# A change to a kernel

A Trainium2 kernel in Tile. Each change is traced through the code before it is run; then its result is given, and at the end why.

## The inputs

From the reference program:

~~~python
D_MODEL = 1024
BATCH = 1
SEQ = 1024
DEPTH = 2
DIFF_HEADS = 4
DIFF_QK_DIM = 32
DIFF_V_DIM = 2 * DIFF_QK_DIM
ATTN_BLOCK = 128
DIL_HEADS = 6
DIL_HEAD_DIM = 64
DIL_PATTERNS = ((128, 1), (512, 4), (2048, 16))
DIL_BLOCK = 128
SSD_HEADS = 6
SSD_HEAD_DIM = 64
SSD_GROUPS = 2
SSD_HEADS_PER_GROUP = SSD_HEADS // SSD_GROUPS
SSD_STATE = 128
SSD_CONV = 4
SSD_CHUNK = 128
SSD_INNER = SSD_HEADS * SSD_HEAD_DIM
SSD_XBC = SSD_INNER + 2 * SSD_GROUPS * SSD_STATE
DIFF_WIDTH = DIFF_HEADS * DIFF_V_DIM
DIL_WIDTH = DIL_HEADS * DIL_HEAD_DIM
MIX_WIDTH = DIFF_WIDTH + DIL_WIDTH + SSD_INNER
IN_SIZES = (DIFF_HEADS * 2 * DIFF_QK_DIM, DIFF_HEADS * 2 * DIFF_QK_DIM, DIFF_WIDTH,
            DIL_WIDTH, DIL_WIDTH, DIL_WIDTH,
            SSD_INNER, SSD_XBC, SSD_HEADS)
IN_WIDTH = sum(IN_SIZES)
IN_OFFSETS = tuple(sum(IN_SIZES[:i + 1]) for i in range(len(IN_SIZES) - 1))
D_FF = 2816
FFN_CONV = 3
ROPE_THETA = 10000.0
NORM_EPS = 1e-6
_drawn_inputs = setup_inputs
def setup_inputs(seed: int = 0) -> dict:
    key = jax.random.key(seed)
    ks = jax.random.split(key, 24)
    f32 = jnp.float32
    def gain(k, n):
        return 1.0 + 0.01 * jax.random.normal(k, (DEPTH, n), f32)
    dt0 = jnp.exp(jax.random.uniform(ks[8], (DEPTH, SSD_HEADS), f32,
                                     math.log(0.001), math.log(0.1)))
    return {
        "x": jax.random.normal(ks[0], (BATCH, SEQ, D_MODEL), f32),
        "pre_mix_norm": gain(ks[1], D_MODEL),
        "w_in": jax.random.normal(ks[2], (DEPTH, D_MODEL, IN_WIDTH), f32) * D_MODEL ** -0.5,
        "diff_lambda": 0.1 * jax.random.normal(ks[3], (DEPTH, 4, DIFF_QK_DIM), f32),
        "diff_head_norm": gain(ks[4], DIFF_V_DIM),
        "ssd_conv_w": jax.random.normal(ks[5], (DEPTH, SSD_CONV, SSD_XBC), f32) * SSD_CONV ** -0.5,
        "ssd_conv_b": 0.01 * jax.random.normal(ks[6], (DEPTH, SSD_XBC), f32),
        "ssd_dt_bias": dt0 + jnp.log(-jnp.expm1(-dt0)),
        "ssd_A_log": jnp.log(jax.random.uniform(ks[9], (DEPTH, SSD_HEADS), f32, 1.0, 16.0)),
        "ssd_D": 1.0 + 0.1 * jax.random.normal(ks[10], (DEPTH, SSD_HEADS), f32),
        "ssd_norm": gain(ks[11], SSD_INNER),
        "w_out": jax.random.normal(ks[12], (DEPTH, MIX_WIDTH, D_MODEL), f32) * MIX_WIDTH ** -0.5,
        "post_mix_norm": gain(ks[13], D_MODEL),
        "pre_ffn_norm": gain(ks[14], D_MODEL),
        "ffn_up": jax.random.normal(ks[15], (DEPTH, D_MODEL, 2 * D_FF), f32) * D_MODEL ** -0.5,
        "ffn_conv_w": jax.random.normal(ks[16], (DEPTH, FFN_CONV, 2 * D_FF), f32) * FFN_CONV ** -0.5,
        "ffn_conv_b": 0.01 * jax.random.normal(ks[17], (DEPTH, 2 * D_FF), f32),
        "ffn_down": jax.random.normal(ks[18], (DEPTH, D_FF, D_MODEL), f32) * D_FF ** -0.5,
        "post_ffn_norm": gain(ks[19], D_MODEL),
    }
def setup_inputs(seed=0):
    import zlib
    import numpy as np
    out = dict(_drawn_inputs(seed))
    spreads = {}
    factors = {'pre_mix_norm': 3.067,
     'diff_head_norm': 25.078,
     'ssd_conv_b': 4.012,
     'ssd_norm': 15.916,
     'post_mix_norm': 4.786,
     'pre_ffn_norm': 4.646,
     'ffn_conv_b': 4.694,
     'post_ffn_norm': 20.382,
     'ssd_D': 4.628}
    for name, (base, spread) in spreads.items():
        noise = np.random.default_rng([zlib.crc32(name.encode()), seed]).standard_normal(out[name].shape)
        drawn = base * np.exp(spread * noise) if base else spread * noise
        out[name] = __import__('jax').numpy.asarray(drawn.astype(out[name].dtype))
    for name, factor in factors.items():
        out[name] = (out[name] * factor).astype(out[name].dtype)
    return out
~~~

## The kernel

This version passes the check below. Parts that the changes do not touch are left out, as marked.

~~~python
import math
from contextlib import ExitStack
from itertools import chain
import numpy as np
import concourse.bass as bass
import concourse.tile as tile
from concourse import mybir
from concourse._compat import with_exitstack
F32 = mybir.dt.float32
F32R = mybir.dt.float32r
AF = mybir.ActivationFunctionType
ALU = mybir.AluOpType
AX = mybir.AxisListType
PSUM = bass.MemoryType.PSUM
DRAM = bass.MemoryType.DRAM
NL = 2
S = 1024
DM = 1024
KT = 8
H = 512
NFF = 22
GROUPS = [(0, 5), (5, 5), (10, 4), (14, 4), (18, 4)]
EPS = 1e-6
FIRST = 6
def weave(dense, nd, mixer, nm):
    done = 0
    for i, _ in enumerate(dense):
        want = min(nm, (i + 1) * nm // nd)
        while done < want:
            next(mixer, None)
            done += 1
    while done < nm:
        next(mixer, None)
        done += 1
IN_ORDER = (
# ... lines 36 to 39 left out
IN_IDX = {n: i for i, n in enumerate(IN_ORDER)}
# ... lines 41 to 67 left out
C_GPRE, C_GFFN, C_GOUT = 0, 8, 16
C_SSD = 24
C_D = C_SSD + 35
C_FFN = C_D + 3
C_TOT = C_FFN + 176
K_ID, K_TRI, K_GT, K_ONE, K_SEL, K_MD, K_ML = 0, 128, 256, 384, 512, 640, 640 + 1024
K_TOT = 640 + 2048
@with_exitstack
def body(ctx, tc, x_in, win, wdt, wout, wup, wdn, cst, gains, dtb, alog, lamp, kst, rope, out):
    nc = tc.nc
    P = 128
    cp = ctx.enter_context(tc.tile_pool(name="cp", bufs=1))
    sp = ctx.enter_context(tc.tile_pool(name="sp", bufs=2))
    ps = ctx.enter_context(tc.tile_pool(name="ps", bufs=2, space=PSUM))
    dp = ctx.enter_context(tc.tile_pool(name="dp", bufs=2, space=DRAM))
    V, A, G, T_, Y = nc.vector, nc.scalar, nc.gpsimd, nc.tensor, nc.sync
    kc = cp.tile([P, K_TOT], F32, name="kc")
    Y.dma_start(kc[:], kst)
    ident = kc[:, K_ID:K_ID + P]
    tri = kc[:, K_TRI:K_TRI + P]
    gts = kc[:, K_GT:K_GT + P]
    ones = kc[:, K_ONE:K_ONE + P]
    sel = kc[:, K_SEL:K_SEL + 8]
    mhalf = kc[:, K_SEL + 8:K_SEL + 16]
    epst = kc[:, K_SEL + 16:K_SEL + 17]
    mdiff = kc[:, K_MD:K_MD + 1024]
    mdil = kc[:, K_ML:K_ML + 1024]
    def acc():
        return ps.tile([P, H], F32, tag="acc", bufs=3, name="acc")
    def big():
        return ps.tile([P, 1024], F32, tag="big", bufs=1, name="big")
    def tr():
        return ps.tile([P, H], F32, tag="tr", bufs=2, name="tr")
    def t2(tag="t2", bufs=4, dt=F32, n=H):
        return sp.tile([P, n], dt, tag=tag, bufs=bufs, name=tag)
    def t4():
        return sp.tile([P, 1024], F32, tag="t4", bufs=3, name="t4")
    def tiny(n=4):
        return sp.tile([P, 8], F32, tag="tiny", bufs=24, name="tiny")
    def fr(ap):
        return ap.bitcast(F32)
    def rstd(ssq, n, scale, eps):
        m = sp.tile([P, 8], F32, tag="rs_m", bufs=4, name="rs_m")
        r = sp.tile([P, 8], F32, tag="rs_r", bufs=4, name="rs_r")
        q = sp.tile([P, 8], F32, tag="rs_q", bufs=4, name="rs_q")
        G.tensor_scalar(m[:, :n], ssq, scale, eps, op0=ALU.mult, op1=ALU.add)
        G.tensor_tensor(r[:, :n], m[:, :n], mhalf[:, :n], op=ALU.pow)
        G.tensor_tensor(q[:, :n], r[:, :n], r[:, :n], op=ALU.mult)
        G.tensor_tensor(q[:, :n], q[:, :n], m[:, :n], op=ALU.mult)
        G.tensor_scalar(q[:, :n], q[:, :n], -0.5, 1.5, op0=ALU.mult, op1=ALU.add)
        G.tensor_tensor(r[:, :n], r[:, :n], q[:, :n], op=ALU.mult)
        return r
    XD = [[dp.tile([P, DM], F32, tag=f"x{t}", name=f"xd{t}") for t in range(8)] for _ in range(1)]
    xsrc = [x_in[t] for t in range(8)]
    def wsplit(src, nk):
        raw = sp.tile([P, KT * P], F32, tag="wr", bufs=2, name="wr")
        Y.dma_start(raw[:, :nk * P], src)
        hi = sp.tile([P, KT * P], F32R, tag="wh", bufs=2, name="wh")
        lo = sp.tile([P, KT * P], F32R, tag="wl", bufs=2, name="wl")
        G.tensor_scalar(hi[:, :nk * P], raw[:, :nk * P], 1.0, 0.0, op0=ALU.mult, op1=ALU.add)
        V.tensor_tensor(lo[:, :nk * P], raw[:, :nk * P], fr(hi[:, :nk * P]), op=ALU.subtract)
        return hi, lo
    def mm3(a, hi, lo, rhs, nk):
        for k in range(nk):
            xh, xl = rhs[k]
            w = slice(k * P, (k + 1) * P)
            T_.matmul(a[:], hi[:, w], xh, start=(k == 0), stop=False)
            T_.matmul(a[:], hi[:, w], xl, start=False, stop=False)
            T_.matmul(a[:], lo[:, w], xh, start=False, stop=(k == nk - 1))
    def act_pair():
        return (sp.tile([P, KT, H], F32R, tag="act", bufs=4, name="ah"),
                sp.tile([P, KT, H], F32R, tag="act", bufs=4, name="al"))
    def rhs_of(pair):
        return [(pair[0][:, k], pair[1][:, k]) for k in range(KT)]
    def load_gain(l, i):
        g = sp.tile([P, DM], F32, tag="gb", bufs=2, name="gb")
        Y.dma_start(g[:], gains[l, i])
        return g
    def pre_tile(t, xt, gb, pair):
        i = t % 4
        r = t4()
        ssq = tiny()
        A.activation(r[:], xt[:], AF.Square, accum_out=ssq[:, 0:1])
        rs = rstd(ssq[:, 0:1], 1, 1.0 / DM, EPS)
        V.scalar_tensor_tensor(r[:], xt[:], rs[:, 0:1], gb[:], op0=ALU.mult, op1=ALU.mult)
        hi, lo = pair
        tk = slice(i * P, (i + 1) * P)
        for q in range(2):
            p = tr()
            for k in range(4):
                c = q * 4 + k
                T_.transpose(p[:, k * P:(k + 1) * P], r[:, c * P:(c + 1) * P], ident)
            d = slice(q * 4, q * 4 + 4)
            pv = p[:].rearrange("p (k t) -> p k t", k=4)
            A.activation(hi[:, d, tk], pv, AF.Copy)
            V.tensor_tensor(lo[:, d, tk], pv, fr(hi[:, d, tk]), op=ALU.subtract)
    def pre(T, gb, pair):
        for i in range(4):
            t = 4 * T + i
            xt = t4()
            Y.dma_start(xt[:], xsrc[t])
            pre_tile(t, xt, gb, pair)
            yield
    def post(T, fT, gb, last, gb2=None, pair=None):
        for i in range(4):
            t = 4 * T + i
            p = big()
            for k in range(KT):
                T_.transpose(p[:, k * P:(k + 1) * P], fT[:, k, i * P:(i + 1) * P], ident)
            xt = t4()
            Y.dma_start(xt[:], xsrc[t])
            r = t4()
            ssq = tiny()
            A.activation(r[:], p[:], AF.Square, accum_out=ssq[:, 0:1])
            rs = rstd(ssq[:, 0:1], 1, 1.0 / DM, EPS)
            V.scalar_tensor_tensor(r[:], p[:], rs[:, 0:1], gb[:], op0=ALU.mult, op1=ALU.mult)
            V.tensor_tensor(xt[:], xt[:], r[:], op=ALU.add)
            if last:
                Y.dma_start(out[t], xt[:])
            else:
                xd = dp.tile([P, DM], F32, tag=f"x{t}", name=f"xd{t}")
                Y.dma_start(xd[:], xt[:])
                xsrc[t] = xd[:]
            if pair is not None:
                pre_tile(t, xt, gb2, pair)
            yield
    def run(*gens):
        for g in gens:
            for _ in g:
                pass
    for l in range(NL):
        lam_init = 0.8 - 0.6 * math.exp(-0.3 * l)
        cs = sp.tile([P, C_TOT], F32, tag="cs", bufs=1, name="cs")
        Y.dma_start(cs[:], cst[l])
        sw = cs[:, C_SSD:C_SSD + 35].rearrange("p (j c) -> p j c", j=7)
        fw = cs[:, C_FFN:C_FFN + 176].rearrange("p (j c) -> p j c", j=44)
        V.tensor_scalar(cs[:, C_SSD:C_SSD + 35], cs[:, C_SSD:C_SSD + 35], 0.5, None, op0=ALU.mult)
        V.tensor_scalar(cs[:, C_FFN:C_FFN + 88], cs[:, C_FFN:C_FFN + 88], 0.5, None, op0=ALU.mult)
        V.tensor_scalar(cs[:, C_GOUT:C_GOUT + 2], cs[:, C_GOUT:C_GOUT + 2], 1.0 - lam_init, None, op0=ALU.mult)
        dD = sp.tile([P, 3, P], F32, tag="dD", bufs=1, name="dD")
        for j in range(3):
            V.tensor_scalar(dD[:, j], ident, cs[:, C_D + j:C_D + j + 1], None, op0=ALU.mult)
        sm = sp.tile([P, 256], F32, tag="sm", bufs=1, name="sm")
        Y.dma_start(sm[:, 0:24], dtb[l])
        Y.dma_start(sm[:, 24:48], alog[l])
        Y.dma_start(sm[:, 48:176], lamp[l])
        nA = sp.tile([P, 24], F32, tag="nA", bufs=1, name="nA")
        A.activation(nA[:], sm[:, 24:48], AF.Exp)
        V.tensor_scalar(nA[:], nA[:], -1.0, None, op0=ALU.mult)
        lt = sp.tile([P, 72], F32, tag="lt", bufs=1, name="lt")
# ... lines 218 to 224 left out
        wd = sp.tile([P, KT, 12], F32R, tag="wd", bufs=1, name="wd")
        wdr = sp.tile([P, KT, 6], F32, tag="wdr", bufs=1, name="wdr")
# ... lines 227 to 229 left out
        def dt_(shape, tag):
            return dp.tile(shape, F32, tag=tag, name=tag)
        DQ = [dt_([8, 64, H], f"DQ{T}") for T in range(2)]
        DK = [dt_([8, 64, H], f"DK{T}") for T in range(2)]
        LQ = [dt_([4, P, H], f"LQ{T}") for T in range(2)]
        LK = [dt_([4, P, H], f"LK{T}") for T in range(2)]
        MX = [dt_([4, P, H], f"MX{T}") for T in range(2)]
        VD = [[dt_([P, 4, P], f"VD{j}_{T}") for T in range(2)] for j in range(5)]
        CX = [dt_([4, P, 10, P], f"CX{T}") for T in range(2)]
        MT = [[dt_([P, H], f"MT{j}_{T}") for T in range(2)] for j in range(8)]
        hT = [None, None]
        cstate = sp.tile([P, 7, 4], F32, tag="cst", bufs=1, name="cstate")
        ustate = sp.tile([P, 44, 2], F32, tag="ust", bufs=1, name="ustate")
        ropeT = {}
        def tables(T, kind):
            c = t2("g", 14)
            s = t2("g", 14)
            Y.dma_start(c[:], rope[2 * kind, :, T * H:(T + 1) * H])
            Y.dma_start(s[:], rope[2 * kind + 1, :, T * H:(T + 1) * H])
            return c, s
        pend = {}
        def conv(a, u, taps, w, state, T):
            n = taps - 1
            A.activation(u[:], a[:], AF.Identity, scale=w[:, n:n + 1], bias=w[:, taps:taps + 1])
            for d in range(1, taps):
                V.scalar_tensor_tensor(u[:, d:], a[:, :H - d], w[:, n - d:n - d + 1], u[:, d:],
                                       op0=ALU.mult, op1=ALU.add)
            if T == 0:
                V.tensor_copy(state, a[:, H - n:H])
            else:
                for d in range(1, taps):
                    V.scalar_tensor_tensor(u[:, 0:d], state[:, n - d:n], w[:, n - d:n - d + 1], u[:, 0:d],
                                           op0=ALU.mult, op1=ALU.add)
        def in_evac(name, T, a):
# ... lines 264 to 289 left out
            else:
# ... lines 291 to 315 left out
                for i, tl in enumerate(tiles):
                    if kind[0] == "d":
                        D = (DQ if kind == "dq" else DK)[T]
                        Y.dma_start(D[:, i * 16:(i + 1) * 16, :], fr(tl[:]))
                    else:
                        D = {"lq": LQ, "lk": LK, "mx": MX}[kind][T]
                        Y.dma_start(D[:, i * 32:(i + 1) * 32, :], fr(tl[:]))
        def in_unit(name, Ts):
            hi, lo = wsplit(win[l, IN_IDX[name]], KT)
            for T in Ts:
                a = acc()
                mm3(a, hi, lo, rhs_of(hT[T]), KT)
                in_evac(name, T, a)
        dtv = [None, None]
        def dt_unit(T):
            a = acc()
            r = rhs_of(hT[T])
            for k in range(KT):
                T_.matmul(a[:12], wd[:, k, :], r[k][0], start=(k == 0), stop=False)
                T_.matmul(a[:6], wd[:, k, 0:6], r[k][1], start=False, stop=(k == KT - 1))
            d = t2("cv", 4)
            A.activation(d[:12], a[:12], AF.Copy)
            p = tr()
            for c in range(4):
                T_.matmul(p[:, c * 6:c * 6 + 6], d[:12, c * P:(c + 1) * P], sel[:12, 0:6], start=(c == 0), stop=(c == 3))
            w = sp.tile([P, 8, 24], F32, tag="dtw", bufs=1, name="dtw")
            v = sp.tile([P, 24 * 5], F32, tag=f"dtv{T}", bufs=1, name="dtv")
            b = [w[:, i] for i in range(8)]
            V.tensor_tensor(b[0], p[:, 0:24], sm[:, 0:24], op=ALU.add)
            V.tensor_scalar(b[1], b[0], -1.0, None, op0=ALU.mult)
            V.tensor_tensor(b[1], b[0], b[1], op=ALU.min)
            A.activation(b[1], b[1], AF.Exp)
            V.tensor_scalar(b[2], b[1], 2.0, None, op0=ALU.add)
            V.reciprocal(b[2], b[2])
            V.tensor_tensor(b[1], b[1], b[2], op=ALU.mult)
            V.tensor_tensor(b[2], b[1], b[1], op=ALU.mult)
            V.tensor_scalar(b[3], b[2], 1.0 / 17, None, op0=ALU.mult)
            for c in (15, 13, 11, 9, 7, 5, 3):
                V.scalar_tensor_tensor(b[3], b[3], 1.0 / c, b[2], op0=ALU.add, op1=ALU.mult)
            V.scalar_tensor_tensor(b[3], b[3], 1.0, b[1], op0=ALU.add, op1=ALU.mult)
            V.tensor_scalar(b[0], b[0], 0.0, None, op0=ALU.max)
            V.scalar_tensor_tensor(v[:, 0:24], b[3], 2.0, b[0], op0=ALU.mult, op1=ALU.add)
            V.tensor_tensor(v[:, 24:48], v[:, 0:24], nA[:], op=ALU.mult)
            p = tr()
            for i, m in enumerate((tri, gts, ones)):
                T_.matmul(p[:, i * 24:(i + 1) * 24], m, v[:, 24:48], start=(i == 0), stop=(i == 2))
            A.activation(v[:, 48:120], p[:, 0:72], AF.Exp)
            dtv[T] = v
        prev = [None]
        def ssd(T):
            v = dtv[T]
            def col(kind, c):
                return v[:, kind * 24 + c * 6:kind * 24 + c * 6 + 6]
            def b6(ap, n):
                return ap.unsqueeze(2).to_broadcast([P, 6, n])
            for c in range(4):
                cxa = sp.tile([P, 8, P], F32, tag="K", bufs=4, name="cxa")
                cxz = sp.tile([P, 4, P], F32, tag="Q", bufs=3, name="cxz")
                Y.dma_start(cxa[:, 0:7], CX[T][c, :, 0:7])
                Y.dma_start(cxz[:, 0:3], CX[T][c, :, 7:10])
                cx = cxa
                at = t2("P", 4, n=1024)
                G.tensor_tensor(at[:, :768].rearrange("p (h s) -> p h s", h=6),
                                tri.unsqueeze(1).to_broadcast([P, 6, P]), b6(col(1, c), P), op=ALU.mult)
                tx = tr()
                for j in range(3):
                    T_.transpose(tx[:, j * P:(j + 1) * P], cx[:, j], ident)
                xdt = sp.tile([P, 2, 512], F32, tag="PT", bufs=2, name="xdt")
                V.tensor_tensor(xdt[:, 0, :384].rearrange("p (h d) -> p h d", h=6),
                                tx[:, :384].rearrange("p (h d) -> p h d", h=6), b6(col(0, c), 64), op=ALU.mult)
                G.tensor_tensor(xdt[:, 1, :384].rearrange("p (h d) -> p h d", h=6),
                                xdt[:, 0, :384].rearrange("p (h d) -> p h d", h=6), b6(col(3, c), 64), op=ALU.mult)
                tb = tr()
                for g in range(2):
                    T_.transpose(tb[:, g * P:(g + 1) * P], cx[:, 3 + g], ident)
                for g in range(2):
                    T_.matmul(tb[:, 256 + g * P:256 + (g + 1) * P], cx[:, 3 + g], cx[:, 5 + g], start=True, stop=True)
                bn = sp.tile([P, 4, 256], F32, tag="vv", bufs=1, name="bn")
                A.activation(bn[:, 0], tb[:, 0:256], AF.Copy)
                V.tensor_tensor(bn[:, 1].rearrange("p (g s) -> p g s", g=2),
                                tb[:, 256:512].rearrange("p (g s) -> p g s", g=2),
                                tri.unsqueeze(1).to_broadcast([P, 2, P]), op=ALU.mult)
                sg = big()
                T_.matmul(sg[:, 0:512], gts, at[:, 0:512], start=True, stop=True)
                T_.matmul(sg[:, 512:768], gts, at[:, 512:768], start=True, stop=True)
                yield
                L = t2("P", 4, n=1024)
                A.activation(L[:, :768], sg[:, :768], AF.Exp)
                V.tensor_tensor(L[:, :768].rearrange("p (g h s) -> p g h s", g=2, h=3),
                                L[:, :768].rearrange("p (g h s) -> p g h s", g=2, h=3),
                                bn[:, 1].rearrange("p (g s) -> p g s", g=2).unsqueeze(2).to_broadcast([P, 2, 3, P]),
                                op=ALU.mult)
                zt = tr()
                for j in range(3):
                    T_.transpose(zt[:, j * P:(j + 1) * P], cxz[:, j], ident)
                first = T == 0 and c == 0
                y = sp.tile([P, 384], F32, tag="y", bufs=2, name="y")
                if not first:
                    yo = tr()
                    for g in range(2):
                        T_.matmul(yo[:, g * 192:(g + 1) * 192], cx[:, 5 + g], prev[0][:, g * 192:(g + 1) * 192],
                                  start=(g == 0), stop=(g == 1))
                    V.tensor_tensor(y[:].rearrange("p (h d) -> p h d", h=6),
                                    yo[:, :384].rearrange("p (h d) -> p h d", h=6), b6(col(2, c), 64), op=ALU.mult)
                yield
                yd = tr()
                for j in range(3):
                    T_.matmul(yd[:, j * P:(j + 1) * P], cx[:, j], dD[:, j], start=(j == 0), stop=False)
                for h in range(6):
                    T_.matmul(yd[:, h * 64:(h + 1) * 64], L[:, h * P:(h + 1) * P], xdt[:, 0, h * 64:(h + 1) * 64],
                              start=False, stop=(h == 5))
                if first:
                    A.activation(y[:], yd[:, :384], AF.Copy)
                else:
                    V.tensor_tensor(y[:], yd[:, :384], y[:], op=ALU.add)
                V.tensor_tensor(y[:], zt[:, :384], y[:], op=ALU.mult)
                st = tr()
                for g in range(2):
                    T_.matmul(st[:, g * 192:(g + 1) * 192], bn[:, 0, g * P:(g + 1) * P], xdt[:, 1, g * 192:(g + 1) * 192],
                              start=(g == 0), stop=(g == 1))
                nv = sp.tile([P, 384], F32, tag="prev", bufs=2, name="prev")
# ... lines 437 to 445 left out
                yq = sp.tile([P, 384], F32, tag="y", bufs=2, name="yq")
# ... lines 447 to 456 left out
                mo = sp.tile([P, 384], F32, tag="y", bufs=2, name="mo")
# ... lines 458 to 460 left out
                yield
        def transpose_p(pt, p, nk):
            for b0 in range(0, nk, 4):
                n = min(4, nk - b0)
                q = tr()
                for b in range(n):
                    T_.transpose(q[:, b * P:(b + 1) * P], p[:, (b0 + b) * P:(b0 + b + 1) * P], ident)
                A.activation(pt[:, b0 * P:(b0 + n) * P], q[:, :n * P], AF.Copy)
        def loadv(j, T):
            vv = sp.tile([P, 8, P], F32, tag="vv", bufs=1, name="vv")
            for t in range(T + 1):
                Y.dma_start(vv[:, t * 4:(t + 1) * 4], VD[j][t][:])
            return vv
        def finish(j, T, on):
            p = tr()
            for i in range(4):
                T_.transpose(p[:, i * P:(i + 1) * P], on[:, i], ident)
            m = t2("cv", 4)
            A.activation(m[:], p[:], AF.Copy)
            Y.dma_start(MT[j][T][:], m[:])
        def dil(T):
            nkt = (T + 1) * 512
            for h in range(6):
                if h % 2 == 0:
                    vv = loadv(2 + h // 2, T)
                    on = sp.tile([P, 4, P], F32, tag="on", bufs=1, name="on")
                q = t2("Q", 3, F32R)
                kh = sp.tile([P, 1024], F32R, tag="K", bufs=4, name="kh")
                kl = sp.tile([P, 1024], F32R, tag="K", bufs=4, name="kl")
                Y.dma_start(fr(q[:]), LQ[T][h] if h < 4 else MX[T][h - 4])
                for t in range(T + 1):
                    src = LK[t][h] if h < 4 else MX[t][h - 2]
                    for i in range(2):
                        Y.dma_start(fr(kh[i * 64:(i + 1) * 64, t * H:(t + 1) * H]), src[0:64])
                        Y.dma_start(fr(kl[i * 64:(i + 1) * 64, t * H:(t + 1) * H]), src[64:128])
                po = ps.tile([P, 4, 64], F32, tag="po", bufs=1, name="po")
                den = tiny()
                mx = tiny()
                nm = tiny()
                for i in range(4):
                    qb = 4 * T + i
                    nk = qb + 1
                    s = big()
                    qs = q[:, i * P:(i + 1) * P]
                    for c in range(0, nk * P, H):
                        n = min(H, nk * P - c)
                        T_.matmul(s[:, c:c + n], qs, kh[:, c:c + n], start=True, stop=False)
                        T_.matmul(s[:, c:c + n], qs, kl[:, c:c + n], start=False, stop=True)
                    p = t2("P", 4, n=1024)
                    V.tensor_tensor_reduce(p[:, :nk * P], s[:, :nk * P], mdil[:, (7 - qb) * P:1024], 1.0, -1e30,
                                           ALU.add, ALU.max, mx[:, i:i + 1])
                    G.tensor_scalar(nm[:, i:i + 1], mx[:, i:i + 1], -0.125, 0.0, op0=ALU.mult, op1=ALU.add)
                    yield
                    A.activation(p[:, :nk * P], p[:, :nk * P], AF.Exp, scale=0.125, bias=nm[:, i:i + 1],
                                 accum_out=den[:, i:i + 1])
                    pt = t2("PT", 2, n=1024)
                    transpose_p(pt, p, nk)
                    yield
                    for b in range(nk):
                        T_.matmul(po[:, i], pt[:, b * P:(b + 1) * P], vv[:, b, (h % 2) * 64:(h % 2) * 64 + 64],
                                  start=(b == 0), stop=(b == nk - 1))
                    yield
                rd = tiny()
                V.reciprocal(rd[:, 0:4], den[:, 0:4])
                V.tensor_tensor(on[:, :, (h % 2) * 64:(h % 2) * 64 + 64], po[:],
                                rd[:, 0:4].unsqueeze(2).to_broadcast([P, 4, 64]), op=ALU.mult)
                if h % 2 == 1:
                    finish(2 + h // 2, T, on)
                yield
        def diff(T):
            sc = 32 ** -0.5
            for h in range(4):
                if h % 2 == 0:
                    vv = loadv(h // 2, T)
                    on = sp.tile([P, 4, P], F32, tag="on", bufs=1, name="on")
                q, k = [], []
                for m in range(2):
                    qt = t2("Q", 3, F32R)
                    kt = sp.tile([P, 1024], F32R, tag="K", bufs=4, name="kt")
                    for i in range(2):
                        Y.dma_start(fr(qt[i * 64:(i + 1) * 64, :]), DQ[T][2 * h + m])
                    for t in range(T + 1):
                        for i in range(2):
                            for r in range(2):
                                o = i * 64 + r * 32
                                Y.dma_start(fr(kt[o:o + 32, t * H:(t + 1) * H]), DK[t][2 * h + m, i * 32:i * 32 + 32])
                    q.append(qt)
                    k.append(kt)
                po = ps.tile([P, 4, 64], F32, tag="po", bufs=1, name="po")
                den = [tiny(), tiny()]
                mx = [tiny(), tiny()]
                nm = [tiny(), tiny()]
                cf = tiny()
                for i in range(4):
                    qb = 4 * T + i
                    nk = qb + 1
                    pp = []
                    for m in range(2):
                        s = big()
                        for c in range(0, nk * P, H):
                            n = min(H, nk * P - c)
                            T_.matmul(s[:, c:c + n], q[m][:, i * P:(i + 1) * P], k[m][:, c:c + n], start=True, stop=True)
                        p = t2("P", 4, n=1024)
                        V.tensor_tensor_reduce(p[:, :nk * P], s[:, :nk * P], mdiff[:, (7 - qb) * P:1024], 1.0, -1e30,
                                               ALU.add, ALU.max, mx[m][:, i:i + 1])
                        G.tensor_scalar(nm[m][:, i:i + 1], mx[m][:, i:i + 1], -sc, 0.0, op0=ALU.mult, op1=ALU.add)
                        A.activation(p[:, :nk * P], p[:, :nk * P], AF.Exp, scale=sc, bias=nm[m][:, i:i + 1],
                                     accum_out=den[m][:, i:i + 1])
                        pp.append(p)
                        yield
                    V.reciprocal(cf[:, i:i + 1], den[1][:, i:i + 1])
                    V.scalar_tensor_tensor(cf[:, i:i + 1], den[0][:, i:i + 1], nlam, cf[:, i:i + 1],
                                           op0=ALU.mult, op1=ALU.mult)
                    V.scalar_tensor_tensor(pp[0][:, :nk * P], pp[1][:, :nk * P], cf[:, i:i + 1], pp[0][:, :nk * P],
                                           op0=ALU.mult, op1=ALU.add)
                    pt = t2("PT", 2, n=1024)
                    transpose_p(pt, pp[0], nk)
                    yield
                    for b in range(nk):
                        T_.matmul(po[:, i], pt[:, b * P:(b + 1) * P], vv[:, b, (h % 2) * 64:(h % 2) * 64 + 64],
                                  start=(b == 0), stop=(b == nk - 1))
                    yield
                rd = tiny()
                V.reciprocal(rd[:, 0:4], den[0][:, 0:4])
                od = sp.tile([P, 4, 64], F32, tag="od", bufs=2, name="od")
                V.tensor_tensor(od[:], po[:], rd[:, 0:4].unsqueeze(2).to_broadcast([P, 4, 64]), op=ALU.mult)
                sq = sp.tile([P, 4, 64], F32, tag="od", bufs=2, name="sq")
                G.tensor_tensor(sq[:], od[:], od[:], op=ALU.mult)
                ssq = tiny()
                V.tensor_reduce(ssq[:, 0:4], sq[:], axis=AX.X, op=ALU.add)
                rs = rstd(ssq[:, 0:4], 4, 1.0 / 64, EPS)
                V.tensor_tensor(on[:, :, (h % 2) * 64:(h % 2) * 64 + 64], od[:],
                                rs[:, 0:4].unsqueeze(2).to_broadcast([P, 4, 64]), op=ALU.mult)
                if h % 2 == 1:
                    finish(h // 2, T, on)
                yield
        def out_load(T):
            pair = act_pair()
            for k in range(KT):
                m = t2("cv", 4)
                Y.dma_start(m[:], MT[k][T][:])
                g = cs[:, C_GOUT + k:C_GOUT + k + 1]
                A.activation(pair[0][:, k], m[:], AF.Copy, scale=g)
                V.scalar_tensor_tensor(pair[1][:, k], m[:], g, fr(pair[0][:, k]), op0=ALU.mult, op1=ALU.subtract)
            return pair
        def out_units(T, pair, oT):
            for c in range(8):
                hi, lo = wsplit(wout[l, c], KT)
                a = acc()
                mm3(a, hi, lo, rhs_of(pair), KT)
                A.activation(oT[:, c], a[:], AF.Copy)
                yield
        def up_pair(T, j, pair):
            us = []
            for q in range(2):
                jj = j + 22 * q
                hi, lo = wsplit(wup[l, jj], KT)
                a = acc()
                mm3(a, hi, lo, rhs_of(pair), KT)
                u = t2("cv", 4)
                conv(a, u, 3, fw[:, jj], ustate[:, jj], T)
                us.append(u)
                if q == 0:
                    th = t2("cv", 4)
                    A.activation(th[:], u[:], AF.Tanh)
                    V.scalar_tensor_tensor(u[:], th[:], 1.0, u[:], op0=ALU.add, op1=ALU.mult)
                    yield
            u, w = us
            V.tensor_tensor(u[:], u[:], w[:], op=ALU.mult)
            gh = t2("g", 14, F32R)
            gl = t2("g", 14, F32R)
            A.activation(gh[:], u[:], AF.Copy)
            V.tensor_tensor(gl[:], u[:], fr(gh[:]), op=ALU.subtract)
            gt[j] = (gh[:], gl[:])
            yield
        gt = {}
        def down_group(T, gi, fT):
            k0, n = GROUPS[gi]
            for c in range(8):
                hi, lo = wsplit(wdn[l, c, :, k0 * P:(k0 + n) * P], n)
                a = acc()
                mm3(a, hi, lo, [gt[k0 + k] for k in range(n)], n)
                if gi == 0:
                    A.activation(fT[:, c], a[:], AF.Copy)
                else:
                    V.tensor_tensor(fT[:, c], a[:], fT[:, c], op=ALU.add)
                yield
        def ffn(T, pair, fT):
            for gi, (k0, n) in enumerate(GROUPS):
                for j in range(k0, k0 + n):
                    yield from up_pair(T, j, pair)
                if gi < len(GROUPS) - 1:
                    yield from down_group(T, gi, fT)
        SSDC = IN_ORDER[:10]
        DILC = IN_ORDER[10:19]
        DIFC = IN_ORDER[19:]
        def units(names, Ts):
            for n in names:
                in_unit(n, Ts)
                yield
        if l == 0:
            g0 = load_gain(l, 0)
            for T in range(2):
                hT[T] = act_pair()
                run(pre(T, g0, hT[T]))
        else:
            hT[0], hT[1] = nextT
        if l == 0:
            run(units(SSDC, (0, 1)))
        else:
            run(units(SSDC[:FIRST], (0,)))
            run(units(SSDC[:FIRST], (1,)))
            run(units(SSDC[FIRST:], (0, 1)))
        dt_unit(0)
        dt_unit(1)
        weave(units(DILC, (0, 1)), 9, ssd(0), 16)
        weave(chain(units(DIFC, (0,)), units(DIFC[:2], (1,))), 8, dil(0), 78)
        weave(units(DIFC[2:], (1,)), 4, diff(0), 68)
        mix1 = chain(dil(1), diff(1), ssd(1))
        pair = out_load(0)
        oT = sp.tile([P, KT, H], F32, tag="act", bufs=4, name="oT")
        weave(out_units(0, pair, oT), 8, mix1, 10)
        g1 = load_gain(l, 1)
        g2 = load_gain(l, 2)
        hp = act_pair()
        run(post(0, oT, g1, False, g2, hp))
        fT0 = sp.tile([P, KT, H], F32, tag="act", bufs=4, name="fT")
        weave(ffn(0, hp, fT0), 44 + 32, mix1, 162 - 10)
        run(mix1)
        pair = out_load(1)
        oT = sp.tile([P, KT, H], F32, tag="act", bufs=4, name="oT")
        run(out_units(1, pair, oT))
        g1 = load_gain(l, 1)
        g2 = load_gain(l, 2)
        hp = act_pair()
        run(post(1, oT, g1, False, g2, hp))
        run(down_group(0, len(GROUPS) - 1, fT0))
        g3 = load_gain(l, 3)
        run(post(0, fT0, g3, l == NL - 1))
        fT1 = sp.tile([P, KT, H], F32, tag="act", bufs=4, name="fT")
        run(ffn(1, hp, fT1))
        if l < NL - 1:
            g0 = load_gain(l + 1, 0)
            n0 = act_pair()
            run(pre(0, g0, n0))
        run(down_group(1, len(GROUPS) - 1, fT1))
        g3 = load_gain(l, 3)
        run(post(1, fT1, g3, l == NL - 1))
        if l < NL - 1:
            n1 = act_pair()
            run(pre(1, g0, n1))
            nextT = (n0, n1)
def constants():
    i = np.arange(128)
    k = np.zeros((128, K_TOT), np.float32)
    k[:, K_ID:K_ID + 128] = np.eye(128)
    k[:, K_TRI:K_TRI + 128] = i[:, None] <= i[None, :]
    k[:, K_GT:K_GT + 128] = i[:, None] > i[None, :]
    k[:, K_ONE:K_ONE + 128] = 1.0
    k[0:6, K_SEL:K_SEL + 6] = np.eye(6)
    k[6:12, K_SEL:K_SEL + 6] = np.eye(6)
    k[:, K_SEL + 8:K_SEL + 16] = -0.5
    j = np.arange(1024)
    d = 896 + i[:, None] - j[None, :]
    k[:, K_MD:K_MD + 1024] = np.where(d >= 0, 0.0, -1e30)
    c = (d <= 128).astype(np.int64) + ((d % 4 == 0) & (d // 4 <= 128)) + ((d % 16 == 0) & (d // 16 <= 128))
    c = np.where(d >= 0, c, 0)
# ... lines 728 to 731 left out
    for f, half in enumerate((16, 32)):
# ... lines 733 to 735 left out
        r[2 * f] = np.tile(np.cos(ang).astype(np.float32), (128 // half, 1))
        r[2 * f + 1] = np.tile(np.sin(ang).astype(np.float32), (128 // half, 1))
    return k, r
def layout(i):
# ... lines 740 to 749 left out
    def chan(a):
        return a.reshape(NL, -1, 128).transpose(0, 2, 1)
    c[:, :, C_GPRE:C_GPRE + 8] = chan(f["pre_mix_norm"])
    c[:, :, C_GFFN:C_GFFN + 8] = chan(f["pre_ffn_norm"])
    c[:, :, C_GOUT:C_GOUT + 2] = chan(np.tile(f["diff_head_norm"], (1, 4)))
# ... lines 755 to 763 left out
    o["dtb"] = np.broadcast_to(np.tile(f["ssd_dt_bias"], (1, 4))[:, None, :], (NL, 128, 24))
    o["alog"] = np.broadcast_to(np.tile(f["ssd_A_log"], (1, 4))[:, None, :], (NL, 128, 24))
# ... lines 766 to 768 left out
_INS = ["x", "win", "wdt", "wout", "wup", "wdn", "cst", "gains", "dtb", "alog", "lamp", "kst", "rope"]
def kernel(**inputs):
# ... lines 771 to 775 left out
    for name in _INS:
        a = lay[name]
        arrays[f"in_{name}"] = a
        args.append(nc.dram_tensor(f"in_{name}", a.shape, mybir.dt.from_np(a.dtype), kind="ExternalInput").ap())
    out = nc.dram_tensor("out_0", (8, 128, 1024), F32, kind="ExternalOutput").ap()
# ... lines 781 to 785 left out
~~~

## The check

Each version is built for the chip and then run in the instruction-level simulator with its race detector on. The run must end, and the outputs must be finite and agree with the reference within bounds. A version can fail by a data race, a semaphore race, a deadlock, NaN or inf, wrong values, a read of memory that it has not written, or a refusal by the build. The simulator fills memory that was never written with NaN and refuses most reads of bytes that still belong to an earlier tile. Tile gives a tile its slot at its first write; tiles of one tag take their slots in the order in which the code first writes them, while other ready work may be reordered; a deadlock over slots is found when the kernel is built.

## Change 1, to the kernel above

~~~diff
--- before.py
+++ after.py
@@ -21,7 +21,8 @@
 NFF = 22
 GROUPS = [(0, 5), (5, 5), (10, 4), (14, 4), (18, 4)]
 EPS = 1e-6
-FIRST = 6
+FIRST = 10
+NLATE = 6
 def weave(dense, nd, mixer, nm):
     done = 0
     for i, _ in enumerate(dense):
@@ -94,10 +95,8 @@
     mdil = kc[:, K_ML:K_ML + 1024]
     def acc():
         return ps.tile([P, H], F32, tag="acc", bufs=3, name="acc")
-    def big():
-        return ps.tile([P, 1024], F32, tag="big", bufs=1, name="big")
-    def tr():
-        return ps.tile([P, H], F32, tag="tr", bufs=2, name="tr")
+    def tr(name="tr"):
+        return ps.tile([P, H], F32, tag="m", bufs=5, name=name)
     def t2(tag="t2", bufs=4, dt=F32, n=H):
         return sp.tile([P, n], dt, tag=tag, bufs=bufs, name=tag)
     def t4():
@@ -127,13 +126,22 @@
         G.tensor_scalar(hi[:, :nk * P], raw[:, :nk * P], 1.0, 0.0, op0=ALU.mult, op1=ALU.add)
         V.tensor_tensor(lo[:, :nk * P], raw[:, :nk * P], fr(hi[:, :nk * P]), op=ALU.subtract)
         return hi, lo
+    hold = [None]
+    lastmm = [None]
+    def queue_behind(ins, before):
+        tc.add_manual_dep(ins.ins, before.ins.name,
+                          mybir.DependencyInfo(mybir.DependencyClass.NoSync, mybir.DependencyReason.DATA),
+                          reason="issue order")
     def mm3(a, hi, lo, rhs, nk):
         for k in range(nk):
             xh, xl = rhs[k]
             w = slice(k * P, (k + 1) * P)
-            T_.matmul(a[:], hi[:, w], xh, start=(k == 0), stop=False)
+            i = T_.matmul(a[:], hi[:, w], xh, start=(k == 0), stop=False)
+            if k == 0 and hold[0] is not None:
+                queue_behind(i, hold[0])
             T_.matmul(a[:], hi[:, w], xl, start=False, stop=False)
-            T_.matmul(a[:], lo[:, w], xh, start=False, stop=(k == nk - 1))
+            i = T_.matmul(a[:], lo[:, w], xh, start=False, stop=(k == nk - 1))
+        lastmm[0] = i
     def act_pair():
         return (sp.tile([P, KT, H], F32R, tag="act", bufs=4, name="ah"),
                 sp.tile([P, KT, H], F32R, tag="act", bufs=4, name="al"))
@@ -171,17 +179,23 @@
     def post(T, fT, gb, last, gb2=None, pair=None):
         for i in range(4):
             t = 4 * T + i
-            p = big()
-            for k in range(KT):
-                T_.transpose(p[:, k * P:(k + 1) * P], fT[:, k, i * P:(i + 1) * P], ident)
             xt = t4()
             Y.dma_start(xt[:], xsrc[t])
             r = t4()
             ssq = tiny()
-            A.activation(r[:], p[:], AF.Square, accum_out=ssq[:, 0:1])
+            pp = []
+            for q in range(2):
+                p = tr()
+                for k in range(4):
+                    T_.transpose(p[:, k * P:(k + 1) * P], fT[:, q * 4 + k, i * P:(i + 1) * P], ident)
+                A.activation(r[:, q * H:(q + 1) * H], p[:], AF.Square, accum_out=ssq[:, q:q + 1])
+                pp.append(p)
+            G.tensor_tensor(ssq[:, 0:1], ssq[:, 0:1], ssq[:, 1:2], op=ALU.add)
             rs = rstd(ssq[:, 0:1], 1, 1.0 / DM, EPS)
-            V.scalar_tensor_tensor(r[:], p[:], rs[:, 0:1], gb[:], op0=ALU.mult, op1=ALU.mult)
-            V.tensor_tensor(xt[:], xt[:], r[:], op=ALU.add)
+            for q in range(2):
+                d = slice(q * H, (q + 1) * H)
+                V.scalar_tensor_tensor(r[:, d], pp[q][:], rs[:, 0:1], gb[:, d], op0=ALU.mult, op1=ALU.mult)
+                G.tensor_tensor(xt[:, d], xt[:, d], r[:, d], op=ALU.add)
             if last:
                 Y.dma_start(out[t], xt[:])
             else:
@@ -395,12 +409,12 @@
                 V.tensor_tensor(bn[:, 1].rearrange("p (g s) -> p g s", g=2),
                                 tb[:, 256:512].rearrange("p (g s) -> p g s", g=2),
                                 tri.unsqueeze(1).to_broadcast([P, 2, P]), op=ALU.mult)
-                sg = big()
-                T_.matmul(sg[:, 0:512], gts, at[:, 0:512], start=True, stop=True)
-                T_.matmul(sg[:, 512:768], gts, at[:, 512:768], start=True, stop=True)
+                L = t2("P", 4, n=1024)
+                for q in range(2):
+                    sg = tr()
+                    T_.matmul(sg[:, :384], gts, at[:, q * 384:(q + 1) * 384], start=True, stop=True)
+                    A.activation(L[:, q * 384:(q + 1) * 384], sg[:, :384], AF.Exp)
                 yield
-                L = t2("P", 4, n=1024)
-                A.activation(L[:, :768], sg[:, :768], AF.Exp)
                 V.tensor_tensor(L[:, :768].rearrange("p (g h s) -> p g h s", g=2, h=3),
                                 L[:, :768].rearrange("p (g h s) -> p g h s", g=2, h=3),
                                 bn[:, 1].rearrange("p (g s) -> p g s", g=2).unsqueeze(2).to_broadcast([P, 2, 3, P]),
@@ -493,22 +507,25 @@
                     for i in range(2):
                         Y.dma_start(fr(kh[i * 64:(i + 1) * 64, t * H:(t + 1) * H]), src[0:64])
                         Y.dma_start(fr(kl[i * 64:(i + 1) * 64, t * H:(t + 1) * H]), src[64:128])
-                po = ps.tile([P, 4, 64], F32, tag="po", bufs=1, name="po")
+                po_ = tr("po")
+                po = po_[:, 0:256].rearrange("p (i d) -> p i d", i=4)
                 den = tiny()
                 mx = tiny()
                 nm = tiny()
                 for i in range(4):
                     qb = 4 * T + i
                     nk = qb + 1
-                    s = big()
                     qs = q[:, i * P:(i + 1) * P]
+                    p = t2("P", 4, n=1024)
                     for c in range(0, nk * P, H):
                         n = min(H, nk * P - c)
-                        T_.matmul(s[:, c:c + n], qs, kh[:, c:c + n], start=True, stop=False)
-                        T_.matmul(s[:, c:c + n], qs, kl[:, c:c + n], start=False, stop=True)
-                    p = t2("P", 4, n=1024)
-                    V.tensor_tensor_reduce(p[:, :nk * P], s[:, :nk * P], mdil[:, (7 - qb) * P:1024], 1.0, -1e30,
-                                           ALU.add, ALU.max, mx[:, i:i + 1])
+                        s = tr()
+                        T_.matmul(s[:, :n], qs, kh[:, c:c + n], start=True, stop=False)
+                        T_.matmul(s[:, :n], qs, kl[:, c:c + n], start=False, stop=True)
+                        o = (7 - qb) * P + c
+                        V.tensor_tensor_reduce(p[:, c:c + n], s[:, :n], mdil[:, o:o + n], 1.0,
+                                               -1e30 if c == 0 else mx[:, i:i + 1],
+                                               ALU.add, ALU.max, mx[:, i:i + 1])
                     G.tensor_scalar(nm[:, i:i + 1], mx[:, i:i + 1], -0.125, 0.0, op0=ALU.mult, op1=ALU.add)
                     yield
                     A.activation(p[:, :nk * P], p[:, :nk * P], AF.Exp, scale=0.125, bias=nm[:, i:i + 1],
@@ -522,7 +539,7 @@
                     yield
                 rd = tiny()
                 V.reciprocal(rd[:, 0:4], den[:, 0:4])
-                V.tensor_tensor(on[:, :, (h % 2) * 64:(h % 2) * 64 + 64], po[:],
+                V.tensor_tensor(on[:, :, (h % 2) * 64:(h % 2) * 64 + 64], po,
                                 rd[:, 0:4].unsqueeze(2).to_broadcast([P, 4, 64]), op=ALU.mult)
                 if h % 2 == 1:
                     finish(2 + h // 2, T, on)
@@ -546,7 +563,8 @@
                                 Y.dma_start(fr(kt[o:o + 32, t * H:(t + 1) * H]), DK[t][2 * h + m, i * 32:i * 32 + 32])
                     q.append(qt)
                     k.append(kt)
-                po = ps.tile([P, 4, 64], F32, tag="po", bufs=1, name="po")
+                po_ = tr("po")
+                po = po_[:, 0:256].rearrange("p (i d) -> p i d", i=4)
                 den = [tiny(), tiny()]
                 mx = [tiny(), tiny()]
                 nm = [tiny(), tiny()]
@@ -556,13 +574,15 @@
                     nk = qb + 1
                     pp = []
                     for m in range(2):
-                        s = big()
+                        p = t2("P", 4, n=1024)
                         for c in range(0, nk * P, H):
                             n = min(H, nk * P - c)
-                            T_.matmul(s[:, c:c + n], q[m][:, i * P:(i + 1) * P], k[m][:, c:c + n], start=True, stop=True)
-                        p = t2("P", 4, n=1024)
-                        V.tensor_tensor_reduce(p[:, :nk * P], s[:, :nk * P], mdiff[:, (7 - qb) * P:1024], 1.0, -1e30,
-                                               ALU.add, ALU.max, mx[m][:, i:i + 1])
+                            s = tr()
+                            T_.matmul(s[:, :n], q[m][:, i * P:(i + 1) * P], k[m][:, c:c + n], start=True, stop=True)
+                            o = (7 - qb) * P + c
+                            V.tensor_tensor_reduce(p[:, c:c + n], s[:, :n], mdiff[:, o:o + n], 1.0,
+                                                   -1e30 if c == 0 else mx[m][:, i:i + 1],
+                                                   ALU.add, ALU.max, mx[m][:, i:i + 1])
                         G.tensor_scalar(nm[m][:, i:i + 1], mx[m][:, i:i + 1], -sc, 0.0, op0=ALU.mult, op1=ALU.add)
                         A.activation(p[:, :nk * P], p[:, :nk * P], AF.Exp, scale=sc, bias=nm[m][:, i:i + 1],
                                      accum_out=den[m][:, i:i + 1])
@@ -583,7 +603,7 @@
                 rd = tiny()
                 V.reciprocal(rd[:, 0:4], den[0][:, 0:4])
                 od = sp.tile([P, 4, 64], F32, tag="od", bufs=2, name="od")
-                V.tensor_tensor(od[:], po[:], rd[:, 0:4].unsqueeze(2).to_broadcast([P, 4, 64]), op=ALU.mult)
+                V.tensor_tensor(od[:], po, rd[:, 0:4].unsqueeze(2).to_broadcast([P, 4, 64]), op=ALU.mult)
                 sq = sp.tile([P, 4, 64], F32, tag="od", bufs=2, name="sq")
                 G.tensor_tensor(sq[:], od[:], od[:], op=ALU.mult)
                 ssq = tiny()
@@ -673,28 +693,35 @@
             run(units(SSDC[FIRST:], (0, 1)))
         dt_unit(0)
         dt_unit(1)
-        weave(units(DILC, (0, 1)), 9, ssd(0), 16)
-        weave(chain(units(DIFC, (0,)), units(DIFC[:2], (1,))), 8, dil(0), 78)
-        weave(units(DIFC[2:], (1,)), 4, diff(0), 68)
+        dil0 = dil(0)
+        weave(chain(units(DILC, (0,)), units(DIFC, (0,))), 15, chain(ssd(0), dil0), 16 + 32)
+        late = DIFC[-NLATE:]
+        t1 = [n for n in DILC + DIFC if n not in late]
+        weave(units(t1, (1,)), len(t1), chain(dil0, diff(0)), 46 + 68)
         mix1 = chain(dil(1), diff(1), ssd(1))
         pair = out_load(0)
         oT = sp.tile([P, KT, H], F32, tag="act", bufs=4, name="oT")
-        weave(out_units(0, pair, oT), 8, mix1, 10)
+        run(out_units(0, pair, oT))
+        hold[0] = lastmm[0]
         g1 = load_gain(l, 1)
         g2 = load_gain(l, 2)
         hp = act_pair()
         run(post(0, oT, g1, False, g2, hp))
+        weave(units(late, (1,)), NLATE, mix1, 12)
+        hold[0] = None
         fT0 = sp.tile([P, KT, H], F32, tag="act", bufs=4, name="fT")
-        weave(ffn(0, hp, fT0), 44 + 32, mix1, 162 - 10)
+        weave(ffn(0, hp, fT0), 44 + 32, mix1, 162 - 12)
         run(mix1)
         pair = out_load(1)
         oT = sp.tile([P, KT, H], F32, tag="act", bufs=4, name="oT")
         run(out_units(1, pair, oT))
+        hold[0] = lastmm[0]
         g1 = load_gain(l, 1)
         g2 = load_gain(l, 2)
         hp = act_pair()
         run(post(1, oT, g1, False, g2, hp))
         run(down_group(0, len(GROUPS) - 1, fT0))
+        hold[0] = None
         g3 = load_gain(l, 3)
         run(post(0, fT0, g3, l == NL - 1))
         fT1 = sp.tile([P, KT, H], F32, tag="act", bufs=4, name="fT")
~~~

### Trace

1. The diff, in order.
- `FIRST` goes from 6 to 10, and `NLATE = 6` is new.
- PSUM tags `big` (1 slot of 1024) and `tr` (2 slots) become one tag `m` with 5 slots of one bank.
- `hold`, `lastmm` and `queue_behind` add issue-order edges from the first matmul of an `mm3`.
- `post` handles each 1024-wide tile as two 512-wide halves, adds the two square sums on GpSimd, and moves the residual add to GpSimd.
- `ssd` makes its segment sums in two 384-wide tiles and writes `L` before the yield.
- `dil` and `diff` take `po` from tag `m`, chunk the scores by 512, and chain the max through `mx`.
- The schedule changes. T=0 input units run first, and T=1 units follow without `late`. `out_units(0)` and `post(0)` then run, followed by the `late` units for T=1. `hold` is set and cleared in two places.

2. PSUM space. `acc` has 3 banks and `m` has 5, so 8 of 8 banks are used. Tag `po` no longer exists, since both sites use `tr("po")`. The space fits exactly.

3. `ssd` halves. For q=0, columns 0:384 of `at` go to `sg[:, :384]` and on to `L[:, 0:384]`. For q=1, the range is 384:768. Together they cover the 768 columns read afterwards. The sum runs over partitions, so splitting the columns changes no value.

4. Chunked scores. Take T=1, i=3: qb=7 and nk=8, so c=0 gives o=0 and n=512, and c=512 gives o=512 and n=512. For qb=4, nk=5: c=0 gives o=384, n=512; c=512 gives o=896, n=128, ending at 1024. For qb=0, o=896 and n=128. Every mask slice equals the old one. The second chunk's initial value is `mx[:, i:i + 1]`, written by the previous chunk on the same Vector queue. Tile tracks that read after write. As a scalar operand, a [P, 1] fp32 column is legal for VectorE.

5. `po` in a shared tag. A `po` tile stays live through one head while `s` and `q` tiles rotate. It is first written after the first block's scores and transposes, and the reader is the final `V.tensor_tensor`. Could five slots jam? In `diff`, `po` takes one slot and the others have short lives. `post` holds two at once. `ssd` holds `zt` across `yo`, `yd` and `st`, which fits. Groups in `po` complete one after the other, so a later start flag clears no open group.

6. `post` operands. `ssq`, `xt` and `r` are SBUF tiles, so GpSimd touches no PSUM. VectorE has one PSUM tensor input. The halves cover 0:512 and 512:1024, and both `ssq` columns are written before the add.

7. Unit counts. The old call wove `units(DIFC, (0,))` plus `DIFC[:2]` as 8 units and `DIFC[2:]` as 4, so `DIFC` has 6 names. `DILC = IN_ORDER[10:19]` has 9. With `NLATE = 6`, `late` is all of `DIFC` and `t1` is the 9 names of `DILC`. The first weave has 15 dense units, and 48 mixer steps equals 16+32. `dil` gives 6 x (4 x 3 + 1) = 78 steps, so 46 remain. `diff` gives 4 x (4 x 4 + 1) = 68. The counts agree.

8. Does `dil0` start before its DRAM inputs are written? After 5 units the mixer has done 16 steps; after 6 it has done 19, so head 0 is loaded with 6 of the 9 `DILC` units done. Whether those 6 include its q, k and v depends on `IN_ORDER` and `in_evac`, which are partly left out. No verdict rests on this.

9. Tag `act`, four slots. Before `out_load(0)`, `hT[0]` holds two and `hT[1]` holds two. The readers of `hT[0]` are `units(SSDC[:FIRST], (0,))` (or the joint units), `dt_unit(0)`, `units(DILC, (0,))` and `units(DIFC, (0,))`. All stand earlier in the code, so its two slots come free and `out_load(0)` writes its `pair` there. Slots in use: `pair` 2, `hT[1]` 2.

10. Who still reads `hT[1]`? `weave(units(late, (1,)), NLATE, mix1, 12)` calls `in_unit(n, (1,))`, which runs `mm3(a, hi, lo, rhs_of(hT[T]), KT)` with T=1. That line stands after `out_units(0)`, after `hp = act_pair()` and after `post`. Both tiles of `hT[1]` therefore stay live until all six late units have run their matmuls.

11. The next first write in the tag is `oT`, at `A.activation(oT[:, c], a[:], AF.Copy)` with c=0. It needs a third slot beyond `hT[1]`. Could `pair` give one up? `pair` is read by `mm3` for c=0 to 7, so it is released only after the unit c=7. Could `hT[1]` give one up? That needs the late matmuls to run early.

12. Could the scheduler hoist the late matmuls? Two things prevent it. First, `acc` has 3 slots, filled in code order. Units c=0, 1 and 2 take them, and c=0's slot is freed only by its activation into `oT`, which has no slot. Unit c=3 cannot start, and the late accumulators come after c=7. Second, `hold[0] = lastmm[0]` puts each late first matmul behind the last matmul of c=7.

13. The cycle on paper: `oT` waits for a slot of `hT[1]` or `pair`; `hT[1]` waits for the late units; these wait for c=7; c=7 waits for an `acc` slot; that slot waits for the write into `oT`. Releasing `pair` also needs c=7. The ring is closed already at l=0.

14. Even past `oT`, `hp = act_pair()` would need two more slots, and `post` writes them before the late units. The demand would be `oT` 1, `hp` 2 and `hT[1]` 2, which is five against four, so the same shortage appears again.

15. The old order did not have this, because `weave(units(DIFC[2:], (1,)), 4, diff(0), 68)` finished all reads of `hT[1]` before `out_load(0)`. The change removes that order and leaves `bufs=4`.

16. The second `hold`: `down_group(0, ...)` follows `out_units(1)` in code order, and its edge points backwards to an earlier matmul. By itself that makes no cycle.

17. Weighing. The slot cycle on `act` holds on every schedule and is found while the kernel is built, before any simulated read could expose step 8. The forecast is a deadlock over slots, at the first write of `oT` in layer 0. What remains uncertain is only an earlier refusal of an operand by the build, and no printed line shows one.

Verdict before the run: it deadlocks (chance of passing: 3 in 100).

### Result

The version deadlocked.

~~~text
DeadlockException: Deadlock detected!
Tile cs_12683 (needed by I-12684, InstDMACopy from kernel.py::215) is waiting for a slot of tag 'cs' (without tag= or offset=, a tile's tag is its name) of pool 'sp' (bufs=1); all of that tag's slots are held by cs_76.
Tile gb_9130 (needed by I-9131, InstDMACopy from kernel.py::152) is waiting for a slot of tag 'gb' (without tag= or offset=, a tile's tag is its name) of pool 'sp' (bufs=2); all of that tag's slots are held by gb_3880, gb_3882.
Tile lt_12699 (needed by I-12700, InstTensorTensor from kernel.py::233) is waiting for a slot of tag 'lt' (without tag= or offset=, a tile's tag is its name) of pool 'sp' (bufs=1); all of that tag's slots are held by lt_92.
Tile vv_4979 (needed by I-4980, InstDMACopy from kernel.py::486) is waiting for a slot of tag 'vv' (without tag= or offset=, a tile's tag is its name) of pool 'sp' (bufs=1); all of that tag's slots are held by vv_4161.
Tile kh_4984 (needed by I-4987, InstDMACopy from kernel.py::508) is waiting for a slot of tag 'K' of pool 'sp' (bufs=4); all of that tag's slots are held by kh_4166, kh_4597, kl_4167, kl_4598.
Tile Q_5313 (needed by I-5316, InstDMACopy from kernel.py::504) is waiting for a slot of tag 'Q' (without tag= or offset=, a tile's tag is its name) of pool 'sp' (bufs=3); all of that tag's slots are held by Q_4165, Q_4596, Q_4983.
Tile oT_3623 (needed by I-3655, InstActivation from kernel.py::631) is waiting for a slot of tag 'act' of pool 'sp' (bufs=4); all of that tag's slots are held by ah_263, ah_3589, al_264, al_3590.
Tile acc_3726 (needed by I-3727, InstMatmult from kernel.py::139) is waiting for a slot of tag 'acc' (without tag= or offset=, a tile's tag is its name) of pool 'ps' (bufs=3); all of that tag's slots are held by acc_3630, acc_3662, acc_3694.
[cut]
~~~

## Trying a fix

Step 13: oT_3623 finds act held by ah_263, al_264 (hT[1]) and ah_3589, al_3590 (pair); acc_3726 is unit c=3, behind acc_3630, acc_3662, acc_3694. Giving the first oT eight g slots keeps the late order and, once pair is released, leaves hp two act slots.

~~~diff
--- before.py
+++ after.py
@@ -188,5 +188,5 @@
                 p = tr()
                 for k in range(4):
-                    T_.transpose(p[:, k * P:(k + 1) * P], fT[:, q * 4 + k, i * P:(i + 1) * P], ident)
+                    T_.transpose(p[:, k * P:(k + 1) * P], fT[q * 4 + k][:, i * P:(i + 1) * P], ident)
                 A.activation(r[:, q * H:(q + 1) * H], p[:], AF.Square, accum_out=ssq[:, q:q + 1])
                 pp.append(p)
@@ -629,5 +629,5 @@
                 a = acc()
                 mm3(a, hi, lo, rhs_of(pair), KT)
-                A.activation(oT[:, c], a[:], AF.Copy)
+                A.activation(oT[c], a[:], AF.Copy)
                 yield
         def up_pair(T, j, pair):
@@ -701,5 +701,5 @@
         mix1 = chain(dil(1), diff(1), ssd(1))
         pair = out_load(0)
-        oT = sp.tile([P, KT, H], F32, tag="act", bufs=4, name="oT")
+        oT = [t2("g", 14)[:] for _ in range(KT)]
         run(out_units(0, pair, oT))
         hold[0] = lastmm[0]
@@ -715,4 +715,5 @@
         pair = out_load(1)
         oT = sp.tile([P, KT, H], F32, tag="act", bufs=4, name="oT")
+        oT = [oT[:, c] for c in range(KT)]
         run(out_units(1, pair, oT))
         hold[0] = lastmm[0]
@@ -724,5 +725,5 @@
         hold[0] = None
         g3 = load_gain(l, 3)
-        run(post(0, fT0, g3, l == NL - 1))
+        run(post(0, [fT0[:, c] for c in range(KT)], g3, l == NL - 1))
         fT1 = sp.tile([P, KT, H], F32, tag="act", bufs=4, name="fT")
         run(ffn(1, hp, fT1))
@@ -733,5 +734,5 @@
         run(down_group(1, len(GROUPS) - 1, fT1))
         g3 = load_gain(l, 3)
-        run(post(1, fT1, g3, l == NL - 1))
+        run(post(1, [fT1[:, c] for c in range(KT)], g3, l == NL - 1))
         if l < NL - 1:
             n1 = act_pair()
~~~

The first oT leaves act, so pair and hT[1] fill its four slots; after c=7, hp takes the slots of pair. Eight of 14 g slots hold oT until post(0) ends, with no added space. The second oT stays in act, since eight g tiles still await down_group(0). Left-out users of g are a small risk. The larger ones are the early dil0 reads of step 8 and the chained maximum, both hidden until now. Chance of passing: 66 in 100.

The patched version produced NaN or inf.

~~~text
NonfiniteError: VD2_0_117 has 65536 nan elements, 100%
~~~

### A second try, on top of the first

The first try's cause held: the slot deadlock is gone, and a fault that it hid shows. VD2_0 is VD[2][0], which dil(0) loads at head 0 by loadv(2, 0). In the first weave, want is (i + 1) * 48 // 15: 16 after five units, 19 after six. ssd(0) yields 16 times, so step 17 enters dil0 with three of nine DILC units to come. All 65536 elements are NaN, so VD2_0 was not written before that read; likely its unit is one of those three, their order being left out. The new 15-unit weave with chain(ssd(0), dil0) set this off, as step 8 asked. The repair must put all DILC units of T=0 before dil0: nine with the 16 ssd steps, then six DIFC units with 32 steps. Later readers stand behind their writers: dil(1) behind t1, diff(1) behind late.

~~~diff
--- before.py
+++ after.py
@@ -695,5 +695,6 @@
         dt_unit(1)
         dil0 = dil(0)
-        weave(chain(units(DILC, (0,)), units(DIFC, (0,))), 15, chain(ssd(0), dil0), 16 + 32)
+        weave(units(DILC, (0,)), 9, ssd(0), 16)
+        weave(units(DIFC, (0,)), 6, dil0, 32)
         late = DIFC[-NLATE:]
         t1 = [n for n in DILC + DIFC if n not in late]
~~~

All nine DILC units of T=0 now stand before the first step of dil0, so VD2_0 and its siblings are written before loadv. The totals hold: 16 for ssd(0), 32 + 46 = 78 for dil(0), 68 for diff(0). T=0 units still precede T=1 units, and no tile is added. What remains open is the chained maximum through mx and whatever the left-out in_evac does when T=0 and T=1 units run apart. Chance of passing: 82 in 100.

The patched version passed the check.

The pass confirms that the NaN in `VD2_0` came from the early `dil0` and that the chained max and `po` in tag `m` hold in the simulator; it settles nothing about a chip. The patch cures the fault, and the late order stays. "must put all DILC units" is too strong: head 1 loads at step 30, after ten units, so just `VD2_0`, loaded at head 0, came late. "yields 16 times" guesses at left-out lines: 3 yields per chunk are printed. Which unit writes `VD2_0` stands in left-out lines too, so the passing run, and not the print, shows that it is among the units that now precede `dil0`.

## Why change 1 failed

Two rules decide the case. First, a slot is held until its tile's last access, here its last reader: the message names `hT[1]` and the pair from `out_load(0)` as the holders of `act`, with `oT_3623` waiting. The earlier kernel finished every read of `hT[1]` before `out_load(0)`. With the first `oT` in 8 of 14 `g` slots, `hT[1]` plus the pair, and later `hT[1]` plus `hp`, need exactly 4, and `late` keeps its place.

Second, Tile takes dependencies from the order in which the code issues the accesses, so a load that stands before the first write of its DRAM tile does not wait for that write. The NaN run shows this for `VD2_0` in `loadv`. The earlier kernel ran all nine `DILC` units, for both T, in the weave before `dil(0)`; the patched version restores that order for T=0.

On a chip. The build stops while the instructions are being ordered, so no program exists and nothing reaches a chip.

The trace in hindsight. The forecast was right; steps 9 to 13 decided it, and the message names the same `act` and `acc` holders. One side statement is false. Step 5: "`ssd` holds `zt` across `yo`, `yd` and `st`"; the last read of `zt`, `V.tensor_tensor(y[:], zt[:, :384], y[:], op=ALU.mult)`, stands before `st = tr()`. Step 14's five against four is sound and is a second shortage, absent from the patched version. Step 8 asked the right question, and its answer rested on left-out lines: `IN_ORDER`, `in_evac`, and the 16 steps of `ssd(0)`, of which the print shows 3 yields per chunk, or 12. The run after the first try answered it. The pass bears out the split `post`, the chunked scores with the chained max of step 4, and `po` in tag `m` of step 5, all of which the patched version keeps.

To carry over. When a change moves the last reader of a tile past later first writes in the same tag, count the live tiles of that tag at each of those writes. Check also whether the moved reader can run early, given its own accumulator tag and any added issue-order edge. Where a change weaves a reader in among its writers, count the steps to its first load: a deadlock at build can hide a read of memory not yet written.
